# A change to a kernel

A Trainium2 kernel in Tile. Each change is traced through the code before it is run; then its result is given, and at the end why.

## The inputs

From the reference program:

~~~python
D_MODEL = 1024
BATCH = 1
SEQ = 512
DEPTH = 2
GRID_W = 64
NA_HEADS = 8
NA_HEAD_DIM = 64
NA_WIN_ROWS = 8
NA_WIN_COLS = 16
NA_W = NA_HEADS * NA_HEAD_DIM
RET_HEADS = 4
RET_QK_DIM = 128
RET_V_DIM = 256
RET_CHUNK = 128
RET_QK_W = RET_HEADS * RET_QK_DIM
RET_V_W = RET_HEADS * RET_V_DIM
ROPE_BASE = 10000.0
IN_SIZES = (NA_W, NA_W, NA_W, RET_QK_W, RET_QK_W, RET_V_W, RET_V_W, D_MODEL, D_MODEL)
IN_SPLITS = tuple(int(s) for s in np.cumsum(IN_SIZES)[:-1])
D_IN = int(sum(IN_SIZES))
D_FF = 2816
CONV_W = 3
PLE_DIM = 256
LN_EPS = 1e-5
GN_EPS = 1e-6
DEEPNORM_ALPHA = (2.0 * DEPTH) ** 0.25
DEEPNORM_BETA = (8.0 * DEPTH) ** -0.25
kernel_name = "hybrid_na2d_retention_deepnorm_encoder"
_drawn_inputs = setup_inputs
def setup_inputs(seed: int = 0) -> dict:
    key = jax.random.key(seed)
    ks = jax.random.split(key, 20)
    f32 = jnp.float32
    nrm = lambda k, shape: jax.random.normal(k, shape, f32)
    beta = DEEPNORM_BETA
    col_scale = np.ones((D_IN,), np.float32)
    col_scale[2 * NA_W:3 * NA_W] = beta
    v0 = 3 * NA_W + 2 * RET_QK_W
    col_scale[v0:v0 + RET_V_W] = beta
    gam = 1.0 - 2.0 ** (-5.0 - np.arange(RET_HEADS))
    base_logit = jnp.asarray(np.log(gam / (1.0 - gam)), f32)
    return {
        "x": nrm(ks[0], (BATCH, SEQ, D_MODEL)),
        "p": nrm(ks[1], (DEPTH, BATCH, SEQ, PLE_DIM)),
        "w_in": nrm(ks[2], (DEPTH, D_MODEL, D_IN)) * (D_MODEL ** -0.5) * jnp.asarray(col_scale),
        "na_rpb": 0.02 * nrm(ks[3], (DEPTH, NA_HEADS, 2 * NA_WIN_ROWS - 1, 2 * NA_WIN_COLS - 1)),
        "ret_decay_f": base_logit + 0.01 * nrm(ks[4], (DEPTH, RET_HEADS)),
        "ret_decay_b": base_logit + 0.01 * nrm(ks[5], (DEPTH, RET_HEADS)),
        "w_branch_a": nrm(ks[6], (DEPTH, NA_W, D_MODEL)) * (NA_W ** -0.5) * beta,
        "w_branch_b": nrm(ks[7], (DEPTH, RET_V_W, D_MODEL)) * (RET_V_W ** -0.5) * beta,
        "w_out": nrm(ks[8], (DEPTH, D_MODEL, D_MODEL)) * (D_MODEL ** -0.5) * beta,
        "ln1_g": 1.0 + 0.02 * nrm(ks[9], (DEPTH, D_MODEL)),
        "ln1_b": 0.02 * nrm(ks[10], (DEPTH, D_MODEL)),
        "w_up": nrm(ks[11], (DEPTH, D_MODEL, 2 * D_FF)) * (D_MODEL ** -0.5) * beta,
        "conv_w": nrm(ks[12], (DEPTH, CONV_W, 2 * D_FF)) * (CONV_W ** -0.5),
        "conv_b": 0.02 * nrm(ks[13], (DEPTH, 2 * D_FF)),
        "w_down": nrm(ks[14], (DEPTH, D_FF, D_MODEL)) * (D_FF ** -0.5) * beta,
        "w_ple_gate": nrm(ks[15], (DEPTH, D_MODEL, D_MODEL)) * (D_MODEL ** -0.5),
        "w_ple_proj": nrm(ks[16], (DEPTH, PLE_DIM, D_MODEL)) * (PLE_DIM ** -0.5) * beta,
        "ln2_g": 1.0 + 0.02 * nrm(ks[17], (DEPTH, D_MODEL)),
        "ln2_b": 0.02 * nrm(ks[18], (DEPTH, D_MODEL)),
    }
def setup_inputs(seed=0):
    import zlib
    import numpy as np
    out = dict(_drawn_inputs(seed))
    spreads = {}
    factors = {'na_rpb': 54.139,
     'ret_decay_f': 22.664,
     'ret_decay_b': 22.888,
     'w_branch_a': 5.787,
     'conv_b': 8.0}
    for name, (base, spread) in spreads.items():
        noise = np.random.default_rng([zlib.crc32(name.encode()), seed]).standard_normal(out[name].shape)
        drawn = base * np.exp(spread * noise) if base else spread * noise
        out[name] = __import__('jax').numpy.asarray(drawn.astype(out[name].dtype))
    for name, factor in factors.items():
        out[name] = (out[name] * factor).astype(out[name].dtype)
    return out
~~~

## The kernel

This version passes the check below. Parts that the changes do not touch are left out, as marked.

~~~python
import math
import numpy as np
import concourse.bass as bass
import concourse.tile as tile
from concourse import mybir
F32 = mybir.dt.float32
F32R = mybir.dt.float32r
AF = mybir.ActivationFunctionType
ALU = mybir.AluOpType
AX = mybir.AxisListType
P = 128
D = 1024
T = 512
DEPTH = 2
# ... lines 15 to 22 left out
N_UNIT = 27
# ... lines 24 to 27 left out
UP0, DN0 = 82, 126
SEGS = (3, 4, 4)
LOOK = 3
HELD = {3: ("a", "c"), 4: ("c",)}
# ... lines 32 to 40 stand in the diff
    on = set()
    def __init__(self, tc, eng, name):
        self.tc, self.eng, self.name = tc, eng, name
    def __getattr__(self, op):
        f = getattr(self.eng, op)
        if self.name not in _Ordered.on:
# ... lines 47 to 56 left out
def _f(a):
    return a.bitcast(F32)
def trunk(tc, wpack, x_nat, x_tr, p_tr, rpb, decay, ln_par, ln_col, conv, cos_t, sin_t, dist, xi_d, zd, mask, ident_d, out):
    nc = _Engines(tc)
    _Ordered.on = set()
    from contextlib import ExitStack
    with ExitStack() as es:
        pool = lambda name, bufs, **k: es.enter_context(tc.tile_pool(name=name, bufs=bufs, **k))
        cp = pool("const", 1)
        up = pool("unit", N_UNIT)
        xp = pool("xt", 1)
# ... lines 68 to 75 left out
        def nm(s):
            cnt[0] += 1
            return f"{s}_{cnt[0]}"
        def unit_r(s):
            return up.tile([P, 2, 512], F32R, tag="u", name=nm(s))
        def unit_f(s, shape=(P, 1024)):
            return up.tile(list(shape), F32, tag="u", name=nm(s))
        def tmp(s, n=512):
            return tp.tile([P, n], F32, tag="t", name=nm(s))
        def bank(s):
            return pp.tile([P, 512], F32, tag="b", name=nm(s))
        def small(s, n):
            return sp.tile([P, n], F32, tag=f"s{n}", name=nm(s))
        ident = cp.tile([P, P], F32, name="ident")
# ... lines 90 to 97 left out
        def split(hi, lo, src, eng=None):
            nc.scalar.copy(hi, src)
            if eng is None:
                nc.vector.tensor_sub(lo, src, _f(hi))
            else:
                eng.tensor_tensor(lo, src, _f(hi), ALU.subtract)
        class Item:
            def __init__(self, kind, src, width, pool=None, plus=None, own=None):
# ... lines 106 to 111 stand in the diff
            if n == 4:
                for i, q in enumerate("acbd"):
                    for j in range(2):
                        pos[q, j] = (l, cb + 2 * i + j, 0, 1024)
            else:
# ... lines 117 to 146 stand in the diff
                            plain(c)
                        tile += 2 * n
                        self.seq += down_items(l, s)
                for it in self.seq:
                    if it.src is not None and it.src[:2] in FIRST:
                        it.eng = nc.gpsimd
                self.nload = self.nprep = self.nget = 0
                self.xw = None
            def add(self, it):
                l, c, o, w = it.plus
# ... lines 157 to 163 left out
                        it.raw = rp.tile([P, 1024], F32, tag="raw", name=nm("raw"))
# ... lines 165 to 168 left out
            def load(self, n, part=None):
                while self.nload < min(n, len(self.seq)):
                    it = self.seq[self.nload]
                    if it.src is not None and it.kind != "t3":
                        self.fetch(it, part)
                        if it.early is not None:
                            self.fetch(it.early)
                    self.nload += part != 0
                    if part == 0:
                        return
            def prep(self, n, part=None):
                while self.nprep < min(n, len(self.seq)):
# ... lines 181 to 186 left out
                                self.xw = [xp.tile([P, 8, 2, 512], F32R, tag="xt", name=nm("xw")), 0]
# ... lines 188 to 191 left out
                            it.hl = (pl.tile([P, 1024], F32R, tag=th, name=nm("hi")), pl.tile([P, 1024], F32R, tag=tl, name=nm("lo")))
                    hi, lo = it.hl
# ... lines 194 to 202 left out
            def get(self, ahead=None):
                if ahead is None:
                    n, room = self.nget + 1, N_W - (self.seq[self.nget].pool is None)
                    while n < min(len(self.seq), self.nget + 1 + DEEP):
                        it = self.seq[n]
                        if it.pool is None:
                            if room == 0:
                                break
                            room -= 1
                        elif it.kind == "w":
                            break
                        n += 1
                    self.prep(n)
                else:
                    self.prep(self.nget + 1 + ahead)
                self.load(self.nprep + LOOK)
                it = self.seq[self.nget]
                w, it.hl = it.hl, None
                self.nget += 1
                return w
        ws = Stream()
        def mm3(ps, lh, ll, rh, rl, start, stop, more=False):
            nc.tensor.matmul(ps, lh, rh, start=start, stop=False, skip_group_check=more)
            nc.tensor.matmul(ps, lh, rl, start=False, stop=False, skip_group_check=more)
            nc.tensor.matmul(ps, ll, rh, start=False, stop=stop, skip_group_check=more)
        def gemm_t(xs, nk=8, wt=None, off=0):
            hi, lo = ws.get() if wt is None else wt
            ps = bank("gt")
            for k in range(nk):
                c = slice(off + k * P, off + (k + 1) * P)
                xh, xl = xs(k)
                mm3(ps, hi[:, c], lo[:, c], xh, xl, k == 0, k == nk - 1)
            return ps
        def gn_part(ps, lh, w, c, t, nchunk):
            hi, lo = w
# ... lines 238 to 241 left out
        def gemm_n(lh, nchunk, pss, upto=None, post=None, ahead=lambda c: None):
            pss += [bank("gn") for _ in range(4)]
            for c in range(nchunk if upto is None else upto):
                w = ws.get(ahead(c))
                for t in range(4):
                    gn_part(pss[t], lh, w, c, t, nchunk)
                    if post is not None and c == nchunk - 1:
                        post(t, pss[t])
                yield
        def gemm_n_tok(lh, nchunk, pss, first):
            w = [ws.get(ahead=nchunk - 1 - c) for c in range(first, nchunk)]
            for t in range(4):
                if t >= len(pss):
                    pss.append(bank("gn"))
                for c in range(first, nchunk):
                    gn_part(pss[t], lh, w[c - first], c, t, nchunk)
                yield t
        def drain(g):
            for _ in g:
                pass
# ... lines 262 to 267 left out
        def to_xt(xt, z, t):
            for h in range(2):
# ... lines 270 to 272 left out
                s3 = ps.rearrange("p (k c) -> p k c", c=P)
                split(xt[:, 4 * h:4 * h + 4, 0, t * P:(t + 1) * P], xt[:, 4 * h:4 * h + 4, 1, t * P:(t + 1) * P], s3)
        def ln_consts(l, which):
            g = unit_f("lng")
            b = unit_f("lnb")
            nc.sync.dma_start(g, ln_par[l, 2 * which:2 * which + 1, :].to_broadcast([P, D]))
            nc.sync.dma_start(b, ln_par[l, 2 * which + 1:2 * which + 2, :].to_broadcast([P, D]))
            return g, b
        def ln_tile(z, st, g, b, parts):
            mv = small("mv", 2)
# ... lines 283 to 288 left out
        def proj_ln(lh, nchunk, z, add, g, b, done, follow):
            st = [sp.tile([P, 2, 6], F32, tag="bn", name=nm("bn")) for _ in range(4)]
# ... lines 291 to 296 left out
            drain(gemm_n(lh, nchunk, [], post=lambda t, ps: half(t, 0, ps), ahead=lambda c: max(2, deep - 2 * (nchunk + n1 - 1 - c))))
            pss = []
            drain(gemm_n(lh, nchunk, pss, upto=n1, ahead=lambda c: max(2, deep - 2 * (n1 - 1 - c))))
            for t in gemm_n_tok(lh, nchunk, pss, nchunk - 4):
                half(t, 1, pss[t])
                ln_tile(z[t], st[t], g, b, 2 if t == 3 else 1)
                if t:
                    done(t - 1)
        warm = tp.tile([P, 512], mybir.dt.bfloat16, tag="t", name="warm")
        nc.vector.memset(warm, 0.0)
        wps = bank("warm")
# ... lines 308 to 321 stand in the diff
        nc.sync.dma_start(zd_sb, zd)
        nc.sync.dma_start(dist_sb, dist)
        nc.sync.dma_start(ident, ident_d)
        nc.sync.dma_start(mask_sb, mask)
        NDL = DEPTH * 8
        lgs = cp.tile([P, NDL], F32, name="lgs")
        nlg = cp.tile([P, NDL], F32, name="nlg")
        zeta = cp.tile([P, DEPTH * 4, 4], F32, name="zeta")
        def decay_logs():
            dl, e, den, s2, acc = (cp.tile([P, NDL], F32, name=f"dl_{i}") for i in range(5))
# ... lines 332 to 347 left out
            for l in range(DEPTH):
# ... lines 349 to 353 left out
        scr = dp.tile([T, D], F32, name="x_scr")
        pending = None
        for l in range(DEPTH):
            xs = lambda k: (xt[:, k, 0, :], xt[:, k, 1, :])
# ... lines 358 to 377 stand in the diff
                    nc.vector.tensor_mul(t1, ps, cos_sb)
                    nc.vector.tensor_mul(t2[64:128], ps[0:64], sin_sb[0:64])
                    nc.vector.tensor_mul(t2[0:64], ps[64:128], sin_sb[64:128])
                else:
                    op = dict(op0=ALU.mult, op1=ALU.mult)
                    nc.vector.scalar_tensor_tensor(t1, ps, sc, cos_sb, **op)
                    nc.vector.scalar_tensor_tensor(t2[64:128], ps[0:64], sc, sin_sb[0:64], **op)
                    nc.vector.scalar_tensor_tensor(t2[0:64], ps[64:128], sc, sin_sb[64:128], **op)
                nc.vector.tensor_add(t1, t1, t2)
                u = unit_r("qk")
                split(u[:, 0, :], u[:, 1, :], t1)
                return u
            def decays(h):
                w = unit_f("wx", (P, 2, 512))
                lf, lb = 8 * l + h, 8 * l + 4 + h
                W = w[:, 0, :384]
                nc.vector.tensor_scalar_mul(W, dist_sb, nlg[:, lb:lb + 1])
                nc.vector.scalar_tensor_tensor(W, dist_sb, lgs[:, lf:lf + 1], W, op0=ALU.mult, op1=ALU.min)
                nc.scalar.activation(W, W, AF.Exp)
# ... lines 397 to 419 stand in the diff
                for c in range(2):
                    ps = bank("s")
                    n = slice(c * 256, (c + 1) * 256)
                    for i in range(2):
                        m = slice((2 * c + 1 - i) * P, (2 * c + 2 - i) * P)
                        mm3(ps[:, i * 256:(i + 1) * 256], k[:, 0, m], k[:, 1, m], q[:, 0, n], q[:, 1, n], True, True)
                    ta = tmp("ta")
                    nc.vector.tensor_mul(ta.rearrange("p (i n) -> p i n", i=2), ps.rearrange("p (i n) -> p i n", i=2),
                                         _ap(W, 0, [[128, 2], [1, 256]]))
                    a = unit_r("a")
                    split(a[:, 0, :], a[:, 1, :], ta)
                    A.append(a)
                ps = bank("kz")
                for j in range(4):
                    nc.tensor.transpose(ps[:, j * P:(j + 1) * P], k1[:, j * P:(j + 1) * P], ident)
                kz = unit_r("kz")
                for j in range(4):
                    c = slice(j * P, (j + 1) * P)
                    z = zeta[:, 4 * l + h, j:j + 1]
# ... lines 439 to 451 stand in the diff
                yb = unit_f("yb", (P, 4, 256))
                qq = qx.pop(h)
                for tq in range(2):
                    ps = bank("o")
                    for i in range(2):
                        t = 2 * tq + i
                        o = ps[:, i * 256:(i + 1) * 256]
# ... lines 459 to 465 stand in the diff
                    st = sp.tile([P, 2, 6], F32, tag="bn", name=nm("gn"))
                    mv = sp.tile([P, 2, 2], F32, tag="gmv", name=nm("gmv"))
                    for i in range(2):
                        nc.vector.bn_stats(st[:, i, :], ps[:, i * 256:(i + 1) * 256])
                        nc.vector.bn_aggr(mv[:, i, :], st[:, i, :])
# ... lines 471 to 477 stand in the diff
                for dv in range(2):
                    ps = bank("ybt")
                    for t in range(4):
                        nc.tensor.transpose(ps[:, t * P:(t + 1) * P], yb[:, t, dv * P:(dv + 1) * P], ident)
                    u = unit_r("ybt")
                    split(u[:, 0, :], u[:, 1, :], ps)
                    ybt[2 * h + dv] = u
# ... lines 485 to 521 stand in the diff
                    return xc[k][:, s, t * P:(t + 1) * P]
                def vn_tile(t, ps):
                    u = vn[t] = up.tile([P, 8, 2, 64], F32R, tag="u", name=nm("vn"))
                    split(u[:, :, 0, :], u[:, :, 1, :], ps.rearrange("p (h f) -> p h f", f=64))
                yield from gemm_n(lhc, 4, [], post=vn_tile)
            ya, yat = {}, {}
            def na_head(h):
                m, rr = h // 2, (h % 2) * 64
                tb = bp.tile([P, 249], F32, tag="tb", name=nm("tb"))
                nc.sync.dma_start(tb, rpb[l, h])
                B = bp.tile([P, 512], F32, tag="B", name=nm("B"))
# ... lines 533 to 535 left out
                S = unit_f("S")
# ... lines 537 to 557 left out
                for g in range(4):
                    nc.scalar.activation(S[:, g * 256:(g + 1) * 256], S[:, g * 256:(g + 1) * 256], AF.Exp,
                                         bias=nmx[:, g:g + 1], accum_out=sm[:, g:g + 1])
# ... lines 561 to 588 left out
                if h % 2:
                    u = yat[m] = unit_r("yat")
                    for o, dims, so, sdims in ((8, [[64, 8], [16, 3], [1, 16]], 0, [[16, 8], [128, 3], [1, 16]]),
                                               (0, [[64, 8], [56, 2], [1, 8]], 384, [[16, 8], [8, 2], [1, 8]])):
                        split(_ap(u[:, 0, :], o, dims), _ap(u[:, 1, :], o, dims), _ap(ya[m], so, sdims))
                yield
            sab = {}
            def gates():
                for m in range(8):
                    sab[m] = unit_f("sab", (P, 2, 512))
                    nc.scalar.activation(sab[m][:, 1, :], gemm_t(xs), AF.Sigmoid)
                    yield
                    bb = gemm_t(lambda k: (ybt[k][:, 0, :], ybt[k][:, 1, :]))
                    nc.vector.tensor_mul(sab[m][:, 1, :], bb, sab[m][:, 1, :])
                    yield
# ... lines 604 to 641 stand in the diff
            while True:
                for g in plan.pop(slot, []):
                    next(g)
                slot += 1
                if next(fl, 0) == 0:
                    break
            assert not plan, plan
            xsrc = x_nat if l == 0 else scr
            xn = []
            for t in range(4):
# ... lines 652 to 657 stand in the diff
                    wa = ws.get()
                ba = gemm_t(lambda k: (yat[k][:, 0, :], yat[k][:, 1, :]), nk=4, wt=wa, off=(m % 2) * 512)
                sa, sb = sab[m][:, 0, :], sab[m][:, 1, :]
                nc.vector.tensor_mul(sa, ba, sa)
                nc.vector.tensor_add(sa, sa, sb)
                u = unit_r("mt")
                split(u[:, 0, :], u[:, 1, :], sa)
                mt.append(u)
            g1, b1 = ln_consts(l, 0)
            pst = unit_f("pst")
# ... lines 668 to 671 left out
            xt = xp.tile([P, 8, 2, 512], F32R, tag="xt", name=nm("x1t"))
# ... lines 673 to 676 left out
            R = [unit_f("R") for _ in range(4)]
            for cb in range(2):
                drain(gemm_n(lambda k, s, t: ptr[k][:, s, t * P:(t + 1) * P], 1, [],
                             post=lambda t, ps: nc.scalar.copy(R[t][:, cb * 512:(cb + 1) * 512], ps)))
            done1(3)
            for cb in range(2):
                c = slice(cb * 512, (cb + 1) * 512)
                def ple_tile(t, ps):
                    sg = tmp("psg")
# ... lines 686 to 688 left out
                drain(gemm_n(lhx, 4, [], post=ple_tile))
# ... lines 690 to 709 left out
            st = [sp.tile([P, 2, 6], F32, tag="bn", name=nm("bn")) for _ in range(4)]
            for s, n in enumerate(SEGS):
                a11, k2, sa, sb, sums = {}, {}, {}, {}, []
# ... lines 713 to 745 left out
                def product(kind, ps, first):
                    drain(products(kind, ps, first))
                def products(kind, ps, first):
                    lh = lhs[kind]
# ... lines 750 to 755 left out
                    for o, (j, kk, i) in enumerate(order):
# ... lines 757 to 763 left out
                        hi, lo = w[j]
# ... lines 765 to 774 left out
                if fin and not last:
                    gb = cp.tile([P, 2, 8], F32, name="gb")
                    nc.sync.dma_start(gb, ln_col[l])
                mv, rs, nmr = {}, {}, {}
# ... lines 779 to 784 left out
                def norm_gb(t, R=R):
# ... lines 786 to 788 left out
                    nc.gpsimd.tensor_tensor(R[t], R[t], g2c, ALU.mult)
                    if t == 0:
                        norm_gb_end(t)
                def norm_gb_end(t, R=R):
                    eng = nc.gpsimd if t == 0 else nc.vector
                    eng.tensor_tensor(R[t], R[t], b2c, ALU.add)
                    nc.sync.dma_start(out[t * P:(t + 1) * P, :], R[t])
                def norm_g(t, R=R):
                    nc.vector.scalar_tensor_tensor(R[t], R[t], mv[t][:, 0:1], g2c, op0=ALU.subtract, op1=ALU.mult)
                def norm_b(t, R=R):
# ... lines 799 to 822 stand in the diff
                    w, x4 = two("w"), two("x4")
                product("a", u, True)
                s_parts(*sums.pop())
                for i in range(2):
                    into(i, N1, u[i])
                product("c", w, s == 0)
# ... lines 829 to 838 left out
                product("d", v, False)
                for i in range(2):
                    into(i, N2, v[i], ALU.subtract)
# ... lines 842 to 844 left out
                product("t3", u, False)
                if fin:
                    for i in range(2):
                        if last:
# ... lines 849 to 854 stand in the diff
                    into(2 + i, N1, u[i])
                    stats(2 + i, 1)
                if not fin:
                    product("t4", x4, s == 0)
                    continue
                t4 = products("t4", x4, s == 0)
                next(t4)
# ... lines 862 to 868 stand in the diff
                next(t4)
                into(3, N1, x4[1])
                stats(3, 0)
                moments(3)
                if last:
                    norm_gb_end(1)
                for i in (2, 3):
                    if last:
                        norm_g(i)
# ... lines 878 to 884 stand in the diff
def _mov(w):
    K, N = w.shape
    return w.reshape(K // 256, 2, P, N // 512, 512).transpose(3, 0, 2, 1, 4).reshape(N // 512, K // 256, P, 1024)
def _blocks(w):
    q = w.reshape(NF // 2, 2, P, 2, 512)
    piece = lambda k, p0, p1: q[p0:p1, "ab".find(k) < 0 and 1 or 0, :, int(k in "bd")].transpose(1, 0, 2).reshape(P, -1)
    ch, p0 = [], 0
    for n in SEGS:
        if n == 4:
            ch += [piece(k, p0 + 2 * j, p0 + 2 * j + 2) for k in "acbd" for j in range(2)]
# ... lines 895 to 899 left out
def _pack(w_in, w_ba, w_bb, w_out, w_up, w_down, w_pg, w_pp):
    ch = []
    q_na, k_na, v_na, q_r, k_r, v_r, g_r, ga, gb = np.split(w_in, np.cumsum([512, 512, 512, 512, 512, 1024, 1024, 1024])[:], axis=1)
    vr, gr, qr, kr = _mov(v_r), _mov(g_r), _stat(q_r), _stat(k_r)
    for hp in range(2):
# ... lines 905 to 907 left out
    qn, kn = _stat(q_na), _stat(k_na)
# ... lines 909 to 951 left out
    return cos_t, sin_t, dist, xi, zd, mask, np.eye(P, dtype=f)
def kernel(x, p, w_in, na_rpb, ret_decay_f, ret_decay_b, w_branch_a, w_branch_b, w_out,
# ... lines 954 to 956 left out
    A = lambda v: np.asarray(v)
# ... lines 958 to 961 left out
    cos_t, sin_t, dist, xi, zd, mask, ident = _consts()
# ... lines 963 to 984 left out
~~~

## The check

Each version is built for the chip and then run in the instruction-level simulator with its race detector on. The run must end, and the outputs must be finite and agree with the reference within bounds. A version can fail by a data race, a semaphore race, a deadlock, NaN or inf, wrong values, a read of memory that it has not written, or a refusal by the build. The simulator fills memory that was never written with NaN and refuses most reads of bytes that still belong to an earlier tile. Tile gives a tile its slot at its first write; tiles of one tag take their slots in the order in which the code first writes them, while other ready work may be reordered; a deadlock over slots is found when the kernel is built.

## Change 1, to the kernel above

~~~diff
--- before.py
+++ after.py
@@ -32,9 +32,13 @@
 FIRST = {(1, 2), (1, 3)}
 XT_HELD = (("t3",), ("t3", "t4"))
 DEEP = 5
-N_ORD = 2
+FILL = ("q1", "k1", "nq0", "nk0", "nq1", "nk1", "q2", "k2", "q3", "k3", "nq2", "nk2", "nq3", "nk3", "vn")
+RET_AT = (0, 4, 8, 12)
 ORD = ('vector', 'scalar', 'tensor', 'gpsimd', 'sync')
-RESIDENT = {(1, c) for c in range(4)} | {(l, c) for l in range(DEPTH) for c in range(68, 72)}
+RESIDENT = {(l, c) for l in range(DEPTH) for c in range(68, 72)}
+VG = ("0a", "0c", "1a", "1c", "0t1", "0t2", "0d", "0t3", "1t1", "0t4", "1t2", "1d", "1t3", "q", "1t4")
+VG_EARLY = "d"
+VG_HELD = ((), ("0a", "0c"))
 def _ap(t, off, dims):
     return bass.AP(t.tensor, t.offset + off, [list(t.ap[0])] + [list(d) for d in dims])
 class _Ordered:
@@ -106,6 +110,22 @@
                 self.kind, self.src, self.width, self.pool, self.plus, self.own = kind, src, width, pool, plus, own
                 self.raw = self.hl = None
                 self.nxt = self.early = self.eng = None
+        def block_items(pos, held, early):
+            out = []
+            prev = {}
+            for kind, src, plus in (("a", "a", None), ("c", "c", None), ("t1", None, "b"), ("t2", None, "d"),
+                                    ("d", "d", None), ("t3", "b", "d"), ("t4", None, "c")):
+                for j in range(2):
+                    at = lambda q: None if q is None else pos[q, j]
+                    it = Item(kind, at(src), pos["a", j][3], plus=at(plus), own=kind in ("a", "t3"), pool=held.get(kind))
+                    if kind in ("a", "t1", "t2", "t4"):
+                        if j in prev:
+                            prev[j].nxt = it
+                        prev[j] = it
+                    if kind == "t3":
+                        [o for o in out if o.kind == early][j].early = it
+                    out.append(it)
+            return out
         def down_items(l, s):
             cb, n = DN0 + 2 * sum(SEGS[:s]), SEGS[s]
             pos = {}
@@ -117,30 +137,36 @@
                 for i, q in enumerate("acbd"):
                     pos[q, 0] = (l, cb + i, 0, 1024)
                     pos[q, 1] = (l, cb + 4 + i // 2, 512 * (i % 2), 512)
-            out = []
-            prev = {}
-            for kind, src, plus in (("a", "a", None), ("c", "c", None), ("t1", None, "b"), ("t2", None, "d"),
-                                    ("d", "d", None), ("t3", "b", "d"), ("t4", None, "c")):
-                for j in range(2):
-                    at = lambda q: None if q is None else pos[q, j]
-                    it = Item(kind, at(src), pos["a", j][3], plus=at(plus), own=kind in ("a", "t3"), pool=up if kind in HELD[n] else None)
-                    if kind in ("a", "t1", "t2", "t4"):
-                        if j in prev:
-                            prev[j].nxt = it
-                        prev[j] = it
-                    if s == len(SEGS) - 1 and kind in XT_HELD[l]:
-                        it.pool = xp
-                    if kind == "t3":
-                        out[j].early = it
-                    out.append(it)
-            return out
+            held = {k: up for k in HELD[n]}
+            if s == len(SEGS) - 1:
+                held.update({k: xp for k in XT_HELD[l]})
+            return block_items(pos, held, "a")
+        def vg_items(l):
+            by = {}
+            for b in range(2):
+                pos = {(q, j): (l, 12 * b + 2 * i + j, 0, 1024) for i, q in enumerate("acbd") for j in range(2)}
+                for it in block_items(pos, {k[1:]: up for k in VG_HELD[l] if k[0] == str(b)}, VG_EARLY):
+                    by.setdefault(f"{b}{it.kind}", []).append(it)
+            by["q"] = [Item("w", (l, 8, 0, 1024), 1024)]
+            return [it for k in VG for it in by[k]]
         class Stream:
             def __init__(self):
                 self.seq = []
                 for l in range(DEPTH):
                     tile = 0
                     plain = lambda c: self.seq.append(Item("w", (l, c, 0, 1024), 1024, pool=up if (l, c) in RESIDENT else None))
-                    for c in range(UP0):
+                    self.seq += vg_items(l)
+                    plain(9)
+                    for f in FILL:
+                        if f[0] in "qk":
+                            h = int(f[1])
+                            plain(12 * (h // 2) + 8 + 2 * (h % 2) + "qk".index(f[0]))
+                        elif f == "vn":
+                            for c in range(32, 36):
+                                plain(c)
+                        else:
+                            plain(24 + 2 * int(f[2]) + "qk".index(f[1]))
+                    for c in range(36, UP0):
                         plain(c)
                     for s, n in enumerate(SEGS):
                         for c in range(UP0 + 2 * tile, UP0 + 2 * (tile + 2 * n)):
@@ -308,14 +334,23 @@
         for _ in range(N_WARM):
             nc.tensor.matmul(wps, warm[:, :P], warm, start=True, stop=True)
         xt = xp.tile([P, 8, 2, 512], F32R, tag="xt", name="xt_0")
-        for k in range(8):
-            if k % 2 == 0:
-                st = unit_f("xst", (P, 2, 512))
-            nc.sync.dma_start(st[:, k % 2, :], x_tr[k])
-            ws.load(1 + k // 2, part=k if k < 2 else None)
-            split(xt[:, k, 0, :], xt[:, k, 1, :], st[:, k % 2, :])
-            if k < 2:
-                ws.prep(1, part=k)
+        xf = {}
+        for h in range(2):
+            ts = slice(h * 256, (h + 1) * 256)
+            for q in range(2):
+                for k in range(4):
+                    if (h, k // 2) not in xf:
+                        xf[h, k // 2] = unit_f("xf", (P, 2, 2, 256))
+                    f = xf[h, k // 2][:, k % 2, q, :]
+                    nc.sync.dma_start(f, x_tr[4 * q + k][:, ts])
+                    i = 4 * q + k
+                    if h == 0 and i in (0, 1):
+                        ws.load(1, part=i)
+                    elif h == 0 and i % 2 == 0:
+                        ws.load(1 + i // 2)
+                    split(xt[:, i, 0, ts], xt[:, i, 1, ts], f)
+                    if h == 0 and i < 2:
+                        ws.prep(1, part=i)
         nc.sync.dma_start(cos_sb, cos_t)
         nc.sync.dma_start(sin_sb, sin_t)
         nc.sync.dma_start(xi_sb, xi_d.to_broadcast([P, 512]))
@@ -358,20 +393,105 @@
             lhx = lambda k, s, t: xt[:, k, s, t * P:(t + 1) * P]
             Vh, Vl, G, qr, kr, qx, kf, wx = ({} for _ in range(8))
             ybt = {}
-            def v_tile(hp, t, ps):
-                for h in (2 * hp, 2 * hp + 1):
-                    if h not in Vh:
-                        Vh[h] = up.tile([P, 4, 256], F32R, tag="u", name=nm("vh"))
-                        Vl[h] = up.tile([P, 4, 256], F32R, tag="u", name=nm("vl"))
-                    split(Vh[h][:, t, :], Vl[h][:, t, :], ps[:, (h % 2) * 256:(h % 2 + 1) * 256])
-            def g_tile(hp, t, ps):
+            def v_tile(hp, t, src):
+                if (hp, t // 2) not in Vh:
+                    Vh[hp, t // 2] = unit_r("vh")
+                    Vl[hp, t // 2] = unit_r("vl")
+                split(Vh[hp, t // 2][:, t % 2, :], Vl[hp, t // 2][:, t % 2, :], src)
+            def g_tile(hp, t, ng):
                 sg = tmp("sg")
-                nc.scalar.activation(sg, ps, AF.Sigmoid)
-                for h in (2 * hp, 2 * hp + 1):
-                    if h not in G:
-                        G[h] = unit_f("g", (P, 4, 256))
-                    c = slice((h % 2) * 256, (h % 2 + 1) * 256)
-                    nc.vector.tensor_mul(G[h][:, t, :], ps[:, c], sg[:, c])
+                nc.scalar.activation(sg, ng, AF.Sigmoid, scale=-1.0)
+                if (hp, t // 2) not in G:
+                    G[hp, t // 2] = unit_f("g", (P, 2, 512))
+                nc.vector.scalar_tensor_tensor(G[hp, t // 2][:, t % 2, :], ng, -1.0, sg, op0=ALU.mult, op1=ALU.mult)
+            def vg_sums(xf):
+                S = {k: (up.tile([P, 4, 256], F32R, tag="u", name=nm("sh")), up.tile([P, 4, 256], F32R, tag="u", name=nm("sl")))
+                     for k in ("t1", "t2", "t3", "d")}
+                op = dict(op0=ALU.mult, op1=ALU.subtract)
+                v = lambda t: t.rearrange("p (k c) -> p k c", k=2)
+                f = {}
+                def part(kind, kp):
+                    r = slice(2 * kp, 2 * kp + 2)
+                    split(S[kind][0][:, r, :], S[kind][1][:, r, :], v(f[kind, kp]))
+                for kp in range(2):
+                    f["t1", kp] = tmp("s1")
+                    nc.vector.tensor_sub(v(f["t1", kp]), xf[1, kp][:, :, 1, :], xf[1, kp][:, :, 0, :])
+                    part("t1", kp)
+                yield S
+                for kp in range(2):
+                    f["t2", kp] = tmp("s2")
+                    nc.vector.scalar_tensor_tensor(v(f["t2", kp]), v(f.pop(("t1", kp))), -1.0, xf[0, kp][:, :, 0, :], **op)
+                    part("t2", kp)
+                yield
+                for kp in range(2):
+                    f["d", kp] = tmp("s4")
+                    nc.vector.scalar_tensor_tensor(v(f["d", kp]), v(f.pop(("t2", kp))), -1.0, xf[0, kp][:, :, 1, :], **op)
+                    part("d", kp)
+                for kp in range(2):
+                    f["t3", kp] = tmp("s3")
+                    nc.vector.tensor_sub(v(f["t3", kp]), xf[0, kp][:, :, 0, :], xf[1, kp][:, :, 0, :])
+                    part("t3", kp)
+                yield
+            def vg(steps):
+                u, v, keep = {}, {}, {}
+                two = lambda name: [bank(name) for _ in range(2)]
+                S = None
+                def product(kind, ps, first):
+                    lh = {"a": lambda k, s, i: xt[:, k, s, i * P:(i + 1) * P],
+                          "c": lambda k, s, i: xt[:, 4 + k, s, i * P:(i + 1) * P],
+                          "t4": lambda k, s, i: xt[:, 4 + k, s, 256 + i * P:256 + (i + 1) * P]}.get(kind)
+                    if lh is None:
+                        lh = lambda k, s, i: S[kind][s][:, k, i * P:(i + 1) * P]
+                    for j in range(2):
+                        hi, lo = ws.get()
+                        for i in range(2):
+                            for kk in range(2):
+                                k, r = 2 * j + kk, slice(kk * 512, (kk + 1) * 512)
+                                mm3(ps[i], lh(k, 0, i), lh(k, 1, i), hi[:, r], lo[:, r], first and k == 0, k == 3, not first)
+                def copies(ps, name):
+                    out = [tmp(name) for _ in range(2)]
+                    for i in range(2):
+                        nc.scalar.copy(out[i], ps[i])
+                    return out
+                for key in VG:
+                    for g in steps.get(key, ()):
+                        r = next(g, None)
+                        S = r if isinstance(r, dict) else S
+                    if key == "q":
+                        q_head(0)
+                        continue
+                    hp, kind = int(key[0]), key[1:]
+                    if kind == "a":
+                        u[hp] = two("u")
+                        product(kind, u[hp], True)
+                        keep[hp, "p1"] = copies(u[hp], "p1")
+                    elif kind == "c":
+                        w = two("w")
+                        product(kind, w, True)
+                        for i, t in enumerate(keep.pop((hp, "p1"))):
+                            nc.vector.tensor_add(t, t, w[i])
+                            v_tile(hp, i, t)
+                    elif kind == "t1":
+                        v[hp] = two("v")
+                        product(kind, v[hp], True)
+                        keep[hp, "p5"] = copies(v[hp], "p5")
+                    elif kind == "t2":
+                        product(kind, u[hp], False)
+                        keep[hp, "u2"] = copies(u[hp], "u2")
+                    elif kind == "d":
+                        product(kind, v[hp], False)
+                        for i, t in enumerate(keep.pop((hp, "u2"))):
+                            nc.vector.tensor_add(t, t, v[hp][i])
+                            g_tile(hp, i, t)
+                    elif kind == "t3":
+                        product(kind, u[hp], False)
+                        for i, t in enumerate(keep.pop((hp, "p5"))):
+                            nc.vector.tensor_add(t, t, u[hp][i])
+                            g_tile(hp, 2 + i, t)
+                    else:
+                        product(kind, u[hp], False)
+                        for i in range(2):
+                            v_tile(hp, 2 + i, u[hp][i])
             def rotated(t1, ps, sc):
                 t2 = tmp("t2")
                 if sc is None:
@@ -397,23 +517,19 @@
                 nc.scalar.activation(w[:, 1, 0:256], xi_sb[:, 0:256], AF.Exp, scale=lgs[:, lb:lb + 1])
                 nc.scalar.activation(w[:, 1, 256:512], xi_sb[:, 256:512], AF.Exp, scale=lgs[:, lf:lf + 1])
                 return w
-            def ret_inputs(hp, first):
-                if not first:
-                    yield from gemm_n(lhx, 4, [], post=lambda t, ps: v_tile(hp, t, ps))
-                yield from gemm_n(lhx, 4, [], post=lambda t, ps: g_tile(hp, t, ps))
-                for h in (2 * hp, 2 * hp + 1):
-                    wx[h] = decays(h)
-                    t1 = tmp("t1")
-                    qr[h] = rotated(t1, gemm_t(xs), None)
-                    nc.vector.tensor_mul(t1, t1, wx[h][:, 1, :])
-                    u = qx[h] = unit_r("qx")
-                    split(u[:, 0, :], u[:, 1, :], t1)
-                    yield
-                    if h % 2 == 0:
-                        kfp = unit_f("kf", (P, 2, 512))
-                    kf[h] = kfp[:, h % 2, :]
-                    kr[h] = rotated(kf[h], gemm_t(xs), P ** -0.5)
-                    yield
+            kfs = {}
+            def q_head(h):
+                wx[h] = decays(h)
+                t1 = tmp("t1")
+                qr[h] = rotated(t1, gemm_t(xs), None)
+                nc.vector.tensor_mul(t1, t1, wx[h][:, 1, :])
+                u = qx[h] = unit_r("qx")
+                split(u[:, 0, :], u[:, 1, :], t1)
+            def k_head(h):
+                if h % 2 == 0:
+                    kfs[h // 2] = unit_f("kf", (P, 2, 512))
+                kf[h] = kfs[h // 2][:, h % 2, :]
+                kr[h] = rotated(kf[h], gemm_t(xs), P ** -0.5)
             def ret_head(h):
                 q, k, k1, W = qr.pop(h), kr.pop(h), kf.pop(h), wx.pop(h)[:, 0, :]
                 A = []
@@ -439,13 +555,14 @@
                     nc.scalar.activation(kz[:, 0, c], ps[:, c], AF.Copy, scale=z)
                     nc.vector.scalar_tensor_tensor(kz[:, 1, c], ps[:, c], z, _f(kz[:, 0, c]), op0=ALU.mult, op1=ALU.subtract)
                 yield
-                vh, vl, gg = Vh.pop(h), Vl.pop(h), G.pop(h)
+                hc = slice((h % 2) * 256, (h % 2 + 1) * 256)
+                vh, vl, gg = (lambda j, x=x: x[h // 2, j // 2][:, j % 2, hc] for x in (Vh, Vl, G))
                 ps = bank("st")
                 for d in range(2):
                     for i in range(2):
                         j = 2 * d + i
                         c = slice(j * P, (j + 1) * P)
-                        mm3(ps[:, d * 256:(d + 1) * 256], kz[:, 0, c], kz[:, 1, c], vh[:, j, :], vl[:, j, :], i == 0, i == 1)
+                        mm3(ps[:, d * 256:(d + 1) * 256], kz[:, 0, c], kz[:, 1, c], vh(j), vl(j), i == 0, i == 1)
                 su = unit_r("su")
                 split(su[:, 0, :], su[:, 1, :], ps)
                 yield
@@ -459,7 +576,7 @@
                         for i2 in range(2):
                             j = 2 * tq + 1 - i2
                             c = slice(i2 * 256 + i * P, i2 * 256 + (i + 1) * P)
-                            mm3(o, A[tq][:, 0, c], A[tq][:, 1, c], vh[:, j, :], vl[:, j, :], i2 == 0, False)
+                            mm3(o, A[tq][:, 0, c], A[tq][:, 1, c], vh(j), vl(j), i2 == 0, False)
                         c = slice(t * P, (t + 1) * P)
                         d = slice((1 - tq) * 256, (2 - tq) * 256)
                         mm3(o, qq[:, 0, c], qq[:, 1, c], su[:, 0, d], su[:, 1, d], False, True)
@@ -471,7 +588,7 @@
                     r = rstd_of(mv[:, :, 1], GN_EPS, 2)
                     for i in range(2):
                         y = yb[:, 2 * tq + i, :]
-                        nc.vector.scalar_tensor_tensor(y, ps[:, i * 256:(i + 1) * 256], mv[:, i, 0:1], gg[:, 2 * tq + i, :],
+                        nc.vector.scalar_tensor_tensor(y, ps[:, i * 256:(i + 1) * 256], mv[:, i, 0:1], gg(2 * tq + i),
                                                        op0=ALU.subtract, op1=ALU.mult)
                         nc.vector.tensor_scalar_mul(y, y, r[:, i:i + 1])
                 yield
@@ -485,37 +602,34 @@
                 yield
             qn, kn, kl, vn = {}, {}, {}, {}
             HALVES = ((slice(0, 64), slice(64, 128)), (slice(64, 128), slice(0, 64)))
-            def na_inputs():
-                xc = {}
-                def column_tiles(k):
-                    for kk in (k, k + 1):
-                        xc[kk] = unit_r("xc")
-                        for i in range(2):
-                            nc.scalar.copy(xc[kk][:, i, :].rearrange("p (t r c) -> p r t c", t=4, c=16),
-                                           xt[:, kk, i, :].rearrange("p (r t c) -> p r t c", t=4, c=16))
-                for m in range(4):
-                    if m == 3:
-                        column_tiles(0)
-                    ps = gemm_t(xs)
-                    qs = tmp("qs")
-                    nc.scalar.activation(_ap(qs, 0, [[16, 8], [128, 3], [1, 16]]), _ap(ps, 8, [[64, 8], [16, 3], [1, 16]]),
-                                         AF.Copy, scale=0.125)
-                    nc.scalar.activation(_ap(qs, 384, [[16, 8], [8, 2], [1, 8]]), _ap(ps, 0, [[64, 8], [56, 2], [1, 8]]),
-                                         AF.Copy, scale=0.125)
-                    u = qn[m] = unit_r("qn")
-                    for i, (a, b) in enumerate(HALVES):
-                        nc.scalar.copy(u[a, i, :], qs[a])
-                        nc.vector.tensor_sub(u[b, i, :], qs[a], _f(u[a, i, :]))
-                    yield
-                    ps = gemm_t(xs)
-                    u = kn[m] = unit_r("kn")
-                    w = kl[m] = unit_r("kl")
-                    for i, (a, b) in enumerate(HALVES):
-                        nc.scalar.copy(u[a, i, :], ps[a])
-                        nc.scalar.copy(u[b, i, :], ps[a])
-                        nc.vector.tensor_sub(w[a, i, :], ps[a], _f(u[a, i, :]))
-                        nc.vector.tensor_sub(w[b, i, :], ps[a], _f(u[a, i, :]))
-                    yield
+            xc = {}
+            def column_tiles(k):
+                for kk in (k, k + 1):
+                    xc[kk] = unit_r("xc")
+                    for i in range(2):
+                        nc.scalar.copy(xc[kk][:, i, :].rearrange("p (t r c) -> p r t c", t=4, c=16),
+                                       xt[:, kk, i, :].rearrange("p (r t c) -> p r t c", t=4, c=16))
+            def na_q(m):
+                ps = gemm_t(xs)
+                qs = tmp("qs")
+                nc.scalar.activation(_ap(qs, 0, [[16, 8], [128, 3], [1, 16]]), _ap(ps, 8, [[64, 8], [16, 3], [1, 16]]),
+                                     AF.Copy, scale=0.125)
+                nc.scalar.activation(_ap(qs, 384, [[16, 8], [8, 2], [1, 8]]), _ap(ps, 0, [[64, 8], [56, 2], [1, 8]]),
+                                     AF.Copy, scale=0.125)
+                u = qn[m] = unit_r("qn")
+                for i, (a, b) in enumerate(HALVES):
+                    nc.scalar.copy(u[a, i, :], qs[a])
+                    nc.vector.tensor_sub(u[b, i, :], qs[a], _f(u[a, i, :]))
+            def na_k(m):
+                ps = gemm_t(xs)
+                u = kn[m] = unit_r("kn")
+                w = kl[m] = unit_r("kl")
+                for i, (a, b) in enumerate(HALVES):
+                    nc.scalar.copy(u[a, i, :], ps[a])
+                    nc.scalar.copy(u[b, i, :], ps[a])
+                    nc.vector.tensor_sub(w[a, i, :], ps[a], _f(u[a, i, :]))
+                    nc.vector.tensor_sub(w[b, i, :], ps[a], _f(u[a, i, :]))
+            def na_v():
                 def lhc(k, s, t):
                     if k % 2 == 0 and k < 6 and k + 2 not in xc:
                         column_tiles(k + 2)
@@ -604,38 +718,34 @@
                 for m in range(8):
                     nc.scalar.activation(sab[m][:, 0, :], gemm_t(xs), AF.Sigmoid)
                     yield
+            sums = vg_sums(xf)
             if l == 0:
-                drain(gemm_n(lhx, 4, [], post=lambda t, ps: v_tile(0, t, ps)))
                 decay_logs()
+                vg({"1a": [sums], "0t1": [sums], "0t2": [sums]})
             else:
-                pss = []
-                for t in gemm_n_tok(lhx, 4, pss, 0):
-                    v_tile(0, t, pss[t])
-                    if t == 1:
-                        pending[0](2, xt)
-                        ws.prep(ws.nget + 3)
-            first = ret_inputs(0, True)
-            if l:
-                for _ in range(N_ORD):
-                    next(first)
-                _Ordered.on = {"vector"}
-                pending[1]()
+                vg({"0c": [pending[0](2, xt, xf)], "1a": [sums], "0t1": [sums], "0t2": [sums]})
                 _Ordered.on = set()
-            drain(first)
+            k_head(0)
             plan = {}
             def at(slot, g):
                 plan.setdefault(slot, []).append(g)
-            for h, s0 in enumerate((0, 4, 12, 16)):
+            for h, s0 in enumerate(RET_AT):
                 g = ret_head(h)
                 for i in (0, 2, 3, 5):
                     at(s0 + i, g)
             for h in range(8):
                 g = na_head(h)
                 for i, s0 in enumerate((20, 22, 25)):
-                    at(s0 + 3 * h, g)
+                    at(s0 - 6 + 3 * h, g)
             def fillers():
-                yield from ret_inputs(1, False)
-                yield from na_inputs()
+                for i, f in enumerate(FILL):
+                    if f == "vn":
+                        yield from na_v()
+                        continue
+                    if FILL[i + 1] == "vn":
+                        column_tiles(0)
+                    {"q": q_head, "k": k_head, "nq": na_q, "nk": na_k}[f[:-1]](int(f[-1]))
+                    yield
                 yield from gates()
             fl = fillers()
             slot = 0
@@ -652,6 +762,11 @@
                 z = unit_f("xn")
                 nc.sync.dma_start(z, xsrc[t * P:(t + 1) * P, :])
                 xn.append(z)
+            if l:
+                g, b = ln_consts(l - 1, 1)
+                for z in xn:
+                    nc.vector.tensor_mul(z, z, g)
+                    nc.vector.tensor_add(z, z, b)
             mt = []
             for m in range(8):
                 if m % 2 == 0:
@@ -799,24 +914,22 @@
                     for c in (N1, N2):
                         nc.vector.scalar_tensor_tensor(R[t][:, c], R[t][:, c], rs[t], b2c[:, c], op0=ALU.mult, op1=ALU.add)
                         nc.sync.dma_start(out[t * P:(t + 1) * P, c], R[t][:, c])
-                def out_pair(t, xt, R=R):
-                    for k in range(0, 8, 2):
+                def out_pair(t, xt, xf, R=R):
+                    h = t // 2
+                    for k in range(4):
+                        if k % 2 == 0:
+                            xf[h, k // 2] = unit_f("xf", (P, 2, 2, 256))
                         ps = bank("tr")
-                        f = tmp("xf")
-                        for kk in range(2):
+                        f = xf[h, k // 2][:, k % 2]
+                        for q in range(2):
                             for i in range(2):
-                                nc.tensor.transpose(ps[:, (2 * kk + i) * P:(2 * kk + i + 1) * P], R[t + i][:, (k + kk) * P:(k + kk + 1) * P], ident)
-                        for kk in range(2):
-                            c = slice(kk * 256, (kk + 1) * 256)
-                            nc.scalar.activation(f[:, c], ps[:, c], AF.Identity, bias=gb[:, 1, k + kk:k + kk + 1], scale=gb[:, 0, k + kk:k + kk + 1])
+                                nc.tensor.transpose(ps[:, (2 * q + i) * P:(2 * q + i + 1) * P], R[t + i][:, (k + 4 * q) * P:(k + 4 * q + 1) * P], ident)
+                        for q in range(2):
+                            kk = k + 4 * q
+                            nc.scalar.activation(f[:, q, :], ps[:, q * 256:(q + 1) * 256], AF.Identity, bias=gb[:, 1, kk:kk + 1], scale=gb[:, 0, kk:kk + 1])
                         ts = slice(t * P, (t + 2) * P)
-                        split(xt[:, k:k + 2, 0, ts], xt[:, k:k + 2, 1, ts], f.rearrange("p (k c) -> p k c", k=2))
-                def natural(R=R, l=l):
-                    g, b = ln_consts(l, 1)
-                    for t in range(4):
-                        nc.vector.tensor_mul(R[t], R[t], g)
-                        nc.vector.tensor_add(R[t], R[t], b)
-                        nc.sync.dma_start(scr[t * P:(t + 1) * P, :], R[t])
+                        split(xt[:, k:k + 5:4, 0, ts], xt[:, k:k + 5:4, 1, ts], f)
+                    yield
                 two = lambda name: [bank(name) for _ in range(2)]
                 u, v = two("u"), two("v")
                 if s == 0:
@@ -849,6 +962,7 @@
                             norm_gb(i)
                         else:
                             norm(i)
+                            nc.sync.dma_start(scr[i * P:(i + 1) * P, :], R[i])
                             ws.prep(ws.nget + 4 + 2 * i)
                 for i in range(2):
                     into(2 + i, N2, u[i], ALU.subtract)
@@ -862,7 +976,8 @@
                 if not last:
                     ws.xw = None
                     xt = xp.tile([P, 8, 2, 512], F32R, tag="xt", name=nm("xt"))
-                    out_pair(0, xt)
+                    xf = {}
+                    drain(out_pair(0, xt, xf))
                 into(2, N1, x4[0])
                 stats(2, 0)
                 moments(2)
@@ -878,7 +993,8 @@
                         norm_b(i)
                     else:
                         norm(i)
-            pending = out_pair, natural
+                        nc.sync.dma_start(scr[i * P:(i + 1) * P, :], R[i])
+            pending = out_pair, None
 def _stat(w):
     K, N = w.shape
     return w.reshape(K // P, P, N // P, P).transpose(2, 1, 0, 3).reshape(N // P, P, K)
~~~

### Trace

1. Hunks in order.
 - Constants: `N_ORD` goes; `FILL`, `RET_AT`, `VG`, `VG_HELD` come; `RESIDENT` loses (1,0..3).
 - `block_items`, `down_items`, `vg_items`, `Stream`: weight order; held items in pool `up` or `xp`.
 - Input loading: four `xf` tiles (tag "u"), tokens in two halves.
 - `v_tile`, `g_tile`, `vg_sums`, `vg`: V and G as a seven-product block multiplication; PSUM tag "b", tags "t" and "u".
 - `q_head`, `k_head`, `ret_head`: V and G indexed by head pair and token half.
 - `na_q`, `na_k`, `na_v`, `column_tiles`: cut into fill pieces.
 - Driver: `RET_AT`, `s0 - 6 + 3 * h`, `fillers`.
 - Layer 1 residual: `scr` now holds unscaled rows, scaled after loading.
 - `out_pair` becomes a generator that fills `xf`.

2. Does the weight order match the reads? `VG` consumes chunks 12b..12b+7, with 8 for "q"; `plain(9)` feeds `k_head(0)`. q1 gives 12·0+8+2 = 10, k1 gives 11, nq0 24, nk1 27, q2 20, k3 23, nk3 31, then vn 32..35, then 36 on. `fillers` walks the same `FILL`. The orders agree.

3. Is the algebra right? From `_mov`, chunk c carries k-tiles 2c and 2c+1, so a and c are V's upper and lower K halves, b and d are G's. `vg_sums` makes t1 = X22−X21, t2 = −t1−X11, d = −t2−X12, t3 = X11−X21. If the unseen `add` only sums, the weights are a+b, a+b+d, b+d, a+b+c+d. Then p1+w is V's first half, u2+v equals −G of the first half, u+p5 is −G of the second, and u after t4 is V's second half. `g_tile` takes −G: `scale=-1.0` and a factor −1.0 give g·sigmoid(g). p5 is copied before d is added to v. The signs close.

4. PSUM accumulation: `first and k == 0` starts each bank once, and later products use start=False on the same bank. Two u pairs plus v or w make at most eight banks if the pool has eight; its size is left out. Copies read between products, and Tile orders those. No value fault here.

5. Slicing: `xt[:, k:k + 5:4, ...]` for k = 3 takes 3 and 7, matching `f` of shape (P,2,256). Closed.

6. Filler arithmetic: 14 pieces, then 4 of vn, so vn moves from indices 20..23 to 14..17, agreeing with −6. ybt of head 3 is written in slot 17, and the first gate that reads it is piece 19. `plan`'s last slot is 25−6+21 = 40, below the 42 gate-inclusive pieces. No missing producer.

7. Does tag "u" with `N_UNIT = 27` hold the live tiles? Layer 0 holds nothing extra for weights at this point. After `vg`: V 8 (two head pairs, two halves, hi and lo), G 4, wx0, qr0, qx0: 15. `k_head(0)` adds kf and kr: 17.
 Slot 0: A 2 and kz, with wx, qr, kr freed, gives 17; q1 gives 20. Slot 1, k1: 21. Slot 2: su replaces kz, nq0: 22. Slot 3: yb, with qx0, A, su freed, gives 19; nk0 21. Slot 4: head 1's A and kz, with wx, qr, kr, kf freed, 20; nq1 21. Slot 5: ybt 2, yb freed, 22; nk1 24. Slot 6: su for kz, 24; q2 27, exactly full.
 Slot 7: yb's first write follows the last read of A[0] and of V[0,0], so it fits. Pair 0's V and G then go: 18, and k2 makes 20.

8. Middle and late trips. Slot 8: 20, q3 23. Slot 9: ybt 4, 24; k3 25. Slot 10: su for kz, nq2 26. Slot 11: yb, with qx2, A and su freed, 23; nk2 25. Slot 12: head 3's first step. A[1]'s write follows the last use of qr3, kr3, wx3, so it fits; with kz in and kf out, 24; nq3 25. Slot 13: head 2's last step (8+5) writes two ybt and frees yb: 26.
 Listed: V 4, G 2, ybt 6, qx3 1, A 2, kz 1, qn 4, kn 3, kl 3 = 26.

9. Slot 13's filler is index 13, "nk3". `if FILL[i + 1] == "vn": column_tiles(0)` runs first and writes two `xc`; then `na_k(3)` writes kn3 and kl3. That asks for 30 of 27. Can other ready work free slots meanwhile?
 - kz: its remaining reads are the "st" matmuls of head 3's second step (slot 14), which need no unit tile. They may run early and free one slot, so xc1 fits at 27.
 - xc 0 and 1: vn's chunk 0 matmuls may run early if banks allow, freeing two, and kn3 and kl3 fit. This is the most generous case.
 - Next in tag order is `su = unit_r("su")` of head 3, step 2. The list at slot 14 puts head 3 before na_head(0), so su precedes `S = unit_f("S")`.

10. At su, even in that generous case, the live set is V 4, G 2, ybt 6, qx3 1, A 2, qn 4, kn 4, kl 4 = 27, with none left for su. Could one of those release first? qx3 is read only in `mm3(o, qq..., su...)`, which reads su. A[0] and V[1,0] get their last reads at i = 1 of tq = 0, in one PSUM bank after i = 0's su matmul, on TensorE; the PSUM page says a start clears the bits of the whole bank, so those writes must keep their order. G is read after these sums. qn, kn and kl wait for na_head, whose S comes after su. ybt waits for gates, which first need ybt of head 3, itself after su. Every release lies behind su.

11. Was this different before? Heads then ran at 0, 4, 12, 16 and V and G were per head: at head 3's su, V and G took 3 tiles instead of 6 and qn, kn, kl 9 instead of 12, so 22. The new packing keeps pair tiles whole, and the sooner q3/k3 and NA pieces pile up with them. The difference is resolved, and the new count stands.

12. Remaining places: layer 1 rescales `xn` with two more unit tiles, after the failure point. `scr` rows are stored before their load and Tile tracks that. What `_Ordered` does is left out.

13. Weighing: algebra, stream order and producers hold, while tag "u" needs a 28th slot in layer 0 at head 3's su, on every schedule found. A cycle over slots is found at the build. The forecast is a deadlock; the remaining doubt is a miscount by one or unseen lines.

Verdict before the run: it deadlocks (chance of passing: 17 in 100).

### Result

The version deadlocked.

~~~text
DeadlockException: Deadlock detected!
Tile tb_478_2762 (needed by I-2763, InstDMACopy from kernel.py::645) is waiting for a slot of tag 'tb' of pool 'bias' (bufs=2); all of that tag's slots are held by tb_421_2441, tb_450_2604.
Tile B_422_2443 (needed by I-2444, InstTensorTensor from kernel.py::649) is waiting for a slot of tag 'B' of pool 'bias' (bufs=2); all of that tag's slots are held by B_345_2032, B_391_2275.
Tile su_343_2027 (needed by I-2028, InstTensorCopy from kernel.py::103) is waiting for a slot of tag 'u' of pool 'unit' (bufs=27); all of that tag's slots are held by a_318_1883, a_321_1895, g_128_788, g_137_833, kl_210_1252, kl_234_1386, kl_315_1865, kl_341_2005, kn_209_1251, kn_233_1385, kn_314_1864, kn_340_2004, qn_193_1148, qn_224_1333, qn_298_1761, qn_329_1946, qx_280_1653, vh_154_925, vh_60_431, vl_155_926, vl_61_432, ybt_226_1343, ybt_228_1351, ybt_282_1661, ybt_284_1669, ybt_331_1956, ybt_333_1964.
Tile hi_381_2221 (needed by I-2223, InstTensorCopy from kernel.py::103) is waiting for a slot of tag 'hi' of pool 'wsplit' (bufs=3); all of that tag's slots are held by hi_336_1973, hi_356_2066, hi_372_2169.
Tile raw_383_2225 (needed by I-2226, InstDMACopy from kernel.py::192) is waiting for a slot of tag 'raw' of pool 'raw' (bufs=3); all of that tag's slots are held by raw_338_1977, raw_358_2070, raw_374_2173.
Tile o_367_2136 (needed by I-2137, InstMatmult from kernel.py::251) is waiting for a slot of tag 'b' of pool 'psum' (bufs=8); all of that tag's slots are held by gn_352_2062, gn_353_2063, gn_354_2064, gn_355_2065, ns_347_2036, ns_348_2042, o_362_2103, st_342_2014.
If the tiles on a line above must be live at the same time, raise bufs= for their tag or give some of them another tag.
  line 1097, in kernel: with tile.TileContext(nc) as tc:
~~~

## Trying a fix

Steps 9 and 10 found this. The third line of the message, `su_343_2027`, is head 3's `su`; its 27 holders are step 10's V 4, G 2, ybt 6, qx 1, A 2, qn 4, kn 4, kl 4. `RET_AT` needs head 3 to finish sooner.

~~~diff
--- before.py
+++ after.py
@@ -34,5 +34,5 @@
 DEEP = 5
 FILL = ("q1", "k1", "nq0", "nk0", "nq1", "nk1", "q2", "k2", "q3", "k3", "nq2", "nk2", "nq3", "nk3", "vn")
-RET_AT = (0, 4, 8, 12)
+RET_AT = (0, 4, 8, 10)
 ORD = ('vector', 'scalar', 'tensor', 'gpsimd', 'sync')
 RESIDENT = {(l, c) for l in range(DEPTH) for c in range(68, 72)}
~~~

With head 3 at 10, 12, 13 and 15, q3 and k3 (pieces 8, 9) still precede it. Tag `u` reaches at most 27 for A[1] in slot 10, holds 25 after slot 12, reaches at most 27 in slot 13, then drops to 17 before xc and nk3. Head 3 again starts four slots before the neighbourhood heads, as in the passing kernel. The remaining risk is that close fit and left-out lines, such as layer 1's held weights. Chance of passing: 77 in 100.

The patched version passed the check.

The run confirms that tag `u` now fits in both layers; the bounds of 27 in slots 10 and 13, like step 8's neighbour in slot 6 (step 7), are hand counts that the run does not print. The `su_343_2027` line is the third that begins with "Tile", and so the fourth line of the message, not the third. The patched version was not run on a chip. The patch cures the fault for the check, keeps the whole change and gives up only the four-slot gap between heads 2 and 3. The worry about layer 1's held weights rested on left-out lines, and the pass settles it.

## Why change 1 failed

Tiles of one tag take their slots in the order in which the code first writes them, so a full tag is fatal when the last read of every holder depends on the waiting tile or on a later one. This is the check's slot rule. Before the change, head 3 started four slots ahead of the first neighbourhood head, and V and G were kept per head; after it, head 3 started two slots ahead, and V and G were kept per head pair.

On a chip. The build stops while the instructions are being ordered, so no program exists and nothing reaches a chip.

The trace in hindsight. The forecast was right. Steps 9 and 10 decided it and hold.

Step 11's 22 does not follow on step 10's basis: 27 less 3 and less 3 is 21, and 22 comes out only if `kz` or `su` itself is counted too. The comparison stands either way.

The order of `S` after `su` can be read from the printed code, but step 10's claim that `qn`, `kn` and `kl` cannot be released before `S` rested partly on `na_head` lines that are left out; the message bears it out, since every qn, kn and kl is still held. Step 9's guess that vn's chunk 0 could run early is supported too: no xc is held and four `gn` banks are.

Step 4's open bank count is settled: the psum pool has 8. The patched version changes only `RET_AT` and keeps the block algebra, the stream order and the residual path, so its pass supports steps 2, 3 and 5 and the remarks of step 12.

To carry over. When a change reorders filler work or merges per-head tiles into shared ones, recount the live tiles of the shared tag slot by slot. Where a first write finds the tag full, check that some holder's last read does not itself depend on that write or on a later one of the tag.
